# A change to a kernel

A Trainium2 kernel in raw Bass. Each change is traced through the code before it is run; then its result is given, and at the end why.

## The inputs

From the reference program:

~~~python
D_MODEL = 1024
BATCH = 1
SEQ = 512
DEPTH = 1
D_MIX = D_MODEL
GDN_HEADS = 4
GDN_DK = 128
GDN_DV = 128
GDN_QK = GDN_HEADS * GDN_DK
GDN_V = GDN_HEADS * GDN_DV
GDN_CONV = 4
GDN_CHUNK = 64
CF_CH = D_MIX - GDN_V
CF_KERNEL = 31
N_EXPERTS = 32
TOP_K = 4
D_FF = D_MODEL
SWIGLU_LIMIT = 7.0
SWIGLU_ALPHA = 1.702
MOE_BLOCK = 128
NORM_EPS = 1e-6
OFF_Q = 0
OFF_K = OFF_Q + GDN_QK
OFF_V = OFF_K + GDN_QK
OFF_Z = OFF_V + GDN_V
OFF_B = OFF_Z + GDN_V
OFF_A = OFF_B + GDN_HEADS
OFF_CF = OFF_A + GDN_HEADS
IN_COLS = OFF_CF + 2 * CF_CH
kernel_name = "hybrid_gdn_conformer_moe_block"
_drawn_inputs = setup_inputs
def setup_inputs(seed: int = 0) -> dict:
    key = jax.random.key(seed)
    ks = jax.random.split(key, 20)
    f32 = jnp.float32
    nrm = lambda k, shape, sc: jax.random.normal(k, shape, f32) * sc
    return {
        "x": jax.random.normal(ks[0], (BATCH, SEQ, D_MODEL), f32),
        "attn_norm_w": 1.0 + nrm(ks[1], (DEPTH, D_MODEL), 0.02),
        "w_in": nrm(ks[2], (DEPTH, D_MODEL, IN_COLS), D_MODEL ** -0.5),
        "gdn_conv_w": nrm(ks[3], (DEPTH, GDN_CONV, 2 * GDN_QK + GDN_V), GDN_CONV ** -0.5),
        "gdn_a_log": jnp.log(jax.random.uniform(ks[4], (DEPTH, GDN_HEADS), f32, 1.0, 16.0)),
        "gdn_dt_bias": nrm(ks[5], (DEPTH, GDN_HEADS), 0.1),
        "gdn_norm_w": 1.0 + nrm(ks[6], (DEPTH, GDN_DV), 0.02),
        "cf_dw_w": nrm(ks[7], (DEPTH, CF_KERNEL, CF_CH), CF_KERNEL ** -0.5),
        "cf_dw_b": nrm(ks[8], (DEPTH, CF_CH), 0.02),
        "cf_ln_w": 1.0 + nrm(ks[9], (DEPTH, CF_CH), 0.02),
        "cf_ln_b": nrm(ks[10], (DEPTH, CF_CH), 0.02),
        "w_out": nrm(ks[11], (DEPTH, D_MIX, D_MODEL), D_MIX ** -0.5),
        "ffn_norm_w": 1.0 + nrm(ks[12], (DEPTH, D_MODEL), 0.02),
        "w_router": nrm(ks[13], (DEPTH, D_MODEL, N_EXPERTS), D_MODEL ** -0.5),
        "b_router": nrm(ks[14], (DEPTH, N_EXPERTS), 0.01),
        "w_gate_up": nrm(ks[15], (DEPTH, N_EXPERTS, D_MODEL, 2 * D_FF), D_MODEL ** -0.5),
        "b_gate_up": nrm(ks[16], (DEPTH, N_EXPERTS, 2 * D_FF), 0.02),
        "w_down": nrm(ks[17], (DEPTH, N_EXPERTS, D_FF, D_MODEL), D_FF ** -0.5),
        "b_down": nrm(ks[18], (DEPTH, N_EXPERTS, D_MODEL), 0.02),
        "final_norm_w": 1.0 + nrm(ks[19], (D_MODEL,), 0.02),
    }
def setup_inputs(seed=0):
    import zlib
    import numpy as np
    out = dict(_drawn_inputs(seed))
    spreads = {}
    factors = {'gdn_dt_bias': 4.383, 'b_gate_up': 5.714, 'b_down': 6.606, 'final_norm_w': 2.831}
    for name, (base, spread) in spreads.items():
        noise = np.random.default_rng([zlib.crc32(name.encode()), seed]).standard_normal(out[name].shape)
        drawn = base * np.exp(spread * noise) if base else spread * noise
        out[name] = __import__('jax').numpy.asarray(drawn.astype(out[name].dtype))
    for name, factor in factors.items():
        out[name] = (out[name] * factor).astype(out[name].dtype)
    return out
~~~

## The kernel

This version passes the check below. Parts that the changes do not touch are left out, as marked.

~~~python
from contextlib import ExitStack
import concourse.bass as bass
from concourse import mybir
F32 = mybir.dt.float32
I32 = mybir.dt.int32
BF16 = mybir.dt.bfloat16
ALU = mybir.AluOpType
ACT = mybir.ActivationFunctionType
AX_X = mybir.AxisListType.X
P = 128
CHUNK = 64
TOP_K = 4
# ... lines 13 to 19 left out
def block_kernel(nc, x, attn_norm_w, w_in, gdn_conv_w, gdn_a_log, gdn_dt_bias, gdn_norm_w, cf_dw_w, cf_dw_b,
                 cf_ln_w, cf_ln_b, w_out, ffn_norm_w, w_router, b_router, w_gate_up, b_gate_up, w_down,
                 b_down, final_norm_w, out):
    _, SEQ, D = x.shape
# ... lines 24 to 27 left out
    TAPS = cf_dw_w.shape[1]
# ... lines 29 to 32 left out
    CT = CF // P
# ... lines 34 to 36 left out
    PAD = TAPS - 1
# ... lines 38 to 40 left out
    SLOT = 2 * D
# ... lines 42 to 47 left out
    wout = w_out[0].rearrange("(c p) n -> p c n", p=P)
    with ExitStack() as ctx:
        def sb(name, cols, dt=F32):
            return ctx.enter_context(nc.sbuf_tensor(name, [P, cols], dt))
        def sem(name):
            return ctx.enter_context(nc.semaphore(name))
        ring = sb("ring", 8 * SLOT)
        dslots = sb("dslots", 4 * SLOT)
        rows = sb("rows", T * D)
        hbuf = sb("hbuf", T * D)
        wq = sb("wq", 8 * 512)
        qkbuf = sb("qkbuf", 2 * 2 * SEQ)
        vbuf = sb("vbuf", SEQ)
        intra = sb("intra", H * SEQ)
        zrows = sb("zrows", T * QK)
        convbuf = sb("convbuf", 2 * (SEQ + CONV - 1) + 2 * SEQ)
        sqbuf = sb("sqbuf", 2 * SEQ)
        kbg = sb("kbg", SEQ)
        ffnw = sb("ffnw", D)
        consts = sb("consts", 17 * P)
        small = sb("small", 2048)
        slot_no = sb("slot_no", GROUPS * P, BF16)
        idx = sb("idx", STAGES * GROUPS, I32)
        idx_in, idx_out = sb("idx_in", GROUPS, I32), sb("idx_out", GROUPS, I32)
        n_iter = sb("n_iter", 1, I32)
        left = sb("left", ROUNDS_MAX * E + 2, I32)
        spare = sb("spare", 4 * H)
        count16 = sb("count16", 2 * P, BF16)
        tri16, ones16 = count16[:, 0:P], count16[:, P:2 * P]
        def view(t, start, *dims):
            n = 1
            for d in dims:
                n *= d
            v = t[:, start:start + n]
            names = "abcd"[:len(dims)]
            if len(dims) > 1:
                v = v.rearrange(f"p ({' '.join(names)}) -> p {' '.join(names)}",
                                **{names[i]: dims[i] for i in range(1, len(dims))})
            return v
        xr = view(rows, 0, T, D)
        ktail = view(rows, 0, H, T, P)
        uval = view(rows, H * SEQ, H, T, P)
        hT = view(hbuf, 0, KC, SEQ)
        x2 = view(hbuf, 0, T, D)
        wqT = view(wq, 0, H, 2 * T, P)
        bgu_rows = wq[0:E, 0:2 * D]
        ubuf = view(dslots, 0, CT, SEQ + PAD)
        o0 = CT * (SEQ + PAD)
        cacc = view(dslots, o0, CT, SEQ)
        o0 += CT * SEQ
        Am, X, XT, Pm, DT, Dm = (view(dslots, o0 + i * SEQ, T, P) for i in range(6))
        o0 += 6 * SEQ
        assert o0 <= 4 * SLOT
        xn = view(convbuf, 0, 2, D)
        zero_rows = intra[:, 0:D]
        thbuf = convbuf[:, 2 * (SEQ + CONV - 1):]
        o0 = 2 * D
        onehot = rows[:, o0:o0 + T * GROUPS * P // 2].bitcast(BF16)
        o0 += T * GROUPS * P // 2
        tg = rows[:, o0:o0 + T * E * 3].bitcast(BF16)
        qT = [qkbuf[:, 2 * SEQ * i:2 * SEQ * i + SEQ] for i in range(2)]
        kT = [qkbuf[:, 2 * SEQ * i + SEQ:2 * SEQ * (i + 1)] for i in range(2)]
        xnT = [view(qkbuf, D * i, KC, P) for i in range(2)]
        vT = vbuf[:, :]
        intraT = view(intra, 0, H, T, P)
        zr = view(zrows, 0, T, QK)
        kbgv = view(kbg, 0, T, P)
        preb = [convbuf[:, i * (SEQ + CONV - 1):(i + 1) * (SEQ + CONV - 1)] for i in range(2)]
        th = [thbuf[:, i * SEQ:(i + 1) * SEQ] for i in range(2)]
        sq = [sqbuf[:, i * SEQ:(i + 1) * SEQ] for i in range(2)]
        (ident, ones, triu, blk, half0, half1, strict, trif) = (consts[:, i * P:(i + 1) * P] for i in range(8))
        LEVELS = [1, 2, 4, 8, 16, 32]
        lmask = {s: consts[:, (8 + i) * P:(9 + i) * P] for i, s in enumerate(LEVELS)}
        lmask1t = consts[:, 16 * P:17 * P]
        epst = consts[:, 14 * P:14 * P + 1]
        zero1 = consts[:, 14 * P + 1:14 * P + 2]
        one1 = consts[:, 14 * P + 2:14 * P + 3]
        iota_e = consts[:, 14 * P + 32:14 * P + 64]
        thr = consts[:, 14 * P + 64:14 * P + 64 + ROUNDS_MAX - 1]
        slotbase = consts[:, 15 * P:15 * P + GROUPS]
        jcol = consts[:, 15 * P + 4:15 * P + 5]
        tokp = consts[:, 15 * P + 5:15 * P + 6]
        off = [0]
        def take(*dims):
            n = 1
            for d in dims:
                n *= d
            v = view(small, off[0], *dims)
            off[0] += n
            return v
        PT = take(CT, 52)
        bgu = take(2 * KC, E)
        wab = take(KC, 2 * H)
        ssx, rstdx = take(T), take(T)
        dtb, nA, bro = take(H), take(H), take(E)
        thb, beta, betah, ya, ym, ye, yl, gg = (take(T, H) for _ in range(8))
        gc, eg, ge, kts = (take(T, H) for _ in range(4))
        gtB = take(2, TH)
        rso, rsl = take(H), take(H)
        ss2, rstd2 = take(T), take(T)
        lg = take(E)
        m8, e4, pr4, sums = take(8), take(TOP_K), take(TOP_K), take(2)
        pos = take(T, E)
        slot_gate = take(STAGES, GROUPS)
# ... lines 152 to 160 left out
        osb = [view(dslots, CT * (SEQ + PAD) + CT * SEQ + i * SEQ, H, P) for i in range(2)]
        osq = view(dslots, CT * (SEQ + PAD) + CT * SEQ + 2 * SEQ, H, P)
        mixT = [view(dslots, CT * (SEQ + PAD) + CT * SEQ + (3 + i) * SEQ, H, P) for i in range(2)]
        normrow = view(dslots, CT * (SEQ + PAD) + CT * SEQ + 5 * SEQ, P)
# ... lines 165 to 196 left out
        params_turned, params_ready, bias_turned, bias_ready = (sem(n) for n in (
            "params_turned", "params_ready", "bias_turned", "bias_ready"))
# ... lines 199 to 203 left out
        proj_done, proj_act, proj_dve = (sem(n) for n in ("proj_done", "proj_act", "proj_dve"))
# ... lines 205 to 209 left out
            "diff_ready", "dec_ready", "dmask_ready", "egb_ready"))
        a_ready, in_ready, kv_ready, qd_ready = (sem(n) for n in ("a_ready", "in_ready", "kv_ready", "qd_ready"))
        p_done, p_ready, xx_done, xx_ready = (sem(n) for n in ("p_done", "p_ready", "xx_done", "xx_ready"))
        uw_done, uw_ready = sem("uw_done"), sem("uw_ready")
        cacc_ready, mean_done, xc_ready, csq_ready, var_done, crs_ready, cy_ready, cth_ready, cmix_ready = (
            sem(n) for n in ("cacc_ready", "mean_done", "xc_ready", "csq_ready", "var_done", "crs_ready",
                             "cy_ready", "cth_ready", "cmix_ready"))
        ws_done, vn_ready, su_done, s_ready, o_done, o_copied = (sem(n) for n in (
            "ws_done", "vn_ready", "su_done", "s_ready", "o_done", "o_copied"))
        osq_ready, oss_ready, ors_ready, mix_ready, mix_turned, mixT_ready = (sem(n) for n in (
            "osq_ready", "oss_ready", "ors_ready", "mix_ready", "mix_turned", "mixT_ready"))
        op_done, x2_ready, rstd2_ready, xn_ready, xn_turned, xnT_ready = (sem(n) for n in (
            "op_done", "x2_ready", "rstd2_ready", "xn_ready", "xn_turned", "xnT_ready"))
        lgT_done, lgT_copied, lg_done, mx_ready, ex_ready, gate_ready = (sem(n) for n in (
            "lgT_done", "lgT_copied", "lg_done", "mx_ready", "ex_ready", "gate_ready"))
        pos_done, route_ready = sem("pos_done"), sem("route_ready")
        gt_done, gt_copied, bd_done, acc_ready = (sem(n) for n in ("gt_done", "gt_copied", "bd_done", "acc_ready"))
        hot_ready, idx_done, idx_ready, gathered, xt_done, xt_ready = (sem(n) for n in (
            "hot_ready", "idx_done", "idx_ready", "gathered", "xt_done", "xt_ready"))
        gu_used, hid_ready, ht_done, g2_ready, sg_ready, act_ready = (sem(n) for n in (
            "gu_used", "hid_ready", "ht_done", "g2_ready", "sg_ready", "act_ready"))
        d_used, y_ready, scattered = sem("d_used"), sem("y_ready"), sem("scattered")
        fss_ready, fin_ready, pool_step, landed = (sem(n) for n in ("fss_ready", "fin_ready", "pool_step",
                                                                    "landed"))
        half_read, router_ready, rows_known = sem("half_read"), sem("router_ready"), sem("rows_known")
        class Own:
            def __init__(self, eng, s):
                self.eng, self.s, self.n = eng, s, 0
            def mark(self, ins):
                ins.then_inc(self.s, 1)
                self.n += 1
            def settle(self):
                self.eng.wait_ge(self.s, self.n)
        TILES = [("cf", i // 2, i % 2) for i in range(2 * CT)]
        TILES += [("qkv", i // 3, i % 3) for i in range(3 * H)]
        TILES += [("z", t, 0) for t in range(T)]
        NT = len(TILES)
        Q0 = 2 * CT
        Z0 = Q0 + 3 * H
        CF_A, CF_B = OFF_CF, OFF_CF + CF
        UNITS = [CF_A, CF_B, CF_A + 256, CF_B + 256, 0, QK, 2 * QK, 256, QK + 256, 2 * QK + 256]
        UNIT_OF = {}
        for i in range(2 * CT):
            UNIT_OF[i] = (2 * (i // 4) + i % 2, (i // 2) % 2)
        for i in range(3 * H):
            UNIT_OF[Q0 + i] = (4 + 3 * (i // 6) + i % 3, (i // 3) % 2)
        NU = len(UNITS) + 2
        LAST_TILE = {}
        for i, (u, _) in UNIT_OF.items():
            LAST_TILE[u] = max(LAST_TILE.get(u, 0), i)
# ... lines 260 to 265 stand in the diff
                return None, []
            h, k = divmod(s - Q0 - 4, 3)
            a = sum(PER_SLOT[:k])
            return h, list(range(a, a + PER_SLOT[k]))
        def unit_ap(u):
            return view(ring, (u % 8) * SLOT, KC, 256) if u < NU - 2 else view(ring, (u % 8) * SLOT, 4, 512)
        def tokens_left(engine, i):
            return engine.value_load(left[0:1, bass.ds(i, 1)], min_val=0, max_val=SEQ)
        def visits_less_two(engine):
            return engine.value_load(n_iter[0:1, 0:1], min_val=E - 2, max_val=E * ROUNDS_MAX - 2)
        def bank_of(s):
            return bank[s % 3]
        PAIRS = [(bank[0], bank[1]), (bank[2], bank[7])]
        block = ctx.enter_context(nc.Block())
        @block.sync
        def _(sp):
            sp.dma_start(xr[:, 0, :], x2d[0:P, :]).then_inc(x_in[0], 16)
            for i, v in enumerate((cf_dw_b, cf_ln_w, cf_ln_b)):
                sp.dma_start(prow[TAPS + i:TAPS + i + 1, :], v).then_inc(param_in, 16)
            sp.dma_start(prow[34:46, :], gdn_conv_w[0].rearrange("w (s c) -> (w s) c", s=3)).then_inc(param_in, 16)
            sp.dma_start(prow[46:48, :], attn_norm_w.rearrange("o (r c) -> (o r) c", r=2)).then_inc(param_in, 16)
            sp.dma_start(prow[48:50, :], ffn_norm_w.rearrange("o (r c) -> (o r) c", r=2)).then_inc(param_in, 16)
            for t in range(1, T):
                sp.dma_start(xr[:, t, :], x2d[t * P:(t + 1) * P, :]).then_inc(x_in[t], 16)
            for u in range(NU):
                if u >= 8:
                    sp.wait_ge(proj_done, LAST_TILE[u - 8] + 1)
                if u < NU - 2:
                    src = win[:, :, UNITS[u]:UNITS[u] + 256]
                else:
                    c = 4 * (u - NU + 2)
                    src = win[:, c:c + 4, OFF_Z:OFF_Z + QK]
                sp.dma_start(unit_ap(u), src).then_inc(slot_in[u % 8], 16)
            for i in range(4):
                sp.wait_ge(proj_done, LAST_TILE[4 + i] + 1)
                sp.dma_start(view(ring, (4 + i) * SLOT, 2, D), wout[:, 2 * i:2 * i + 2, :]).then_inc(
                    slot_in[4 + i], 16)
            def gate_up(i, c):
                e = i % E
                sp.dma_start(view(ring, c * SLOT, SLOT), w_gate_up[0, e, c * P:(c + 1) * P, :]).then_inc(
                    slot_in[c], 16)
            def down(i, u):
                e = i % E
                sp.dma_start(view(dslots, u * SLOT, 2, D),
                             w_down[0, e, 2 * u * P:(2 * u + 2) * P, :].rearrange("(c p) n -> p c n", p=P)
                             ).then_inc(slot_in[8 + u], 16)
            sp.wait_ge(proj_done, NT)
            for t in range(T):
                sp.dma_start(x2[:, t, :], x2d[t * P:(t + 1) * P, :]).then_inc(xres_in[t], 16)
            for c in range(KC):
# ... lines 316 to 350 left out
        def _(pool):
# ... lines 352 to 367 left out
            pool.wait_ge(zeros_ready, 1)
            pool.dma_start(xn_dram[SEQ:NR_ROWS, :], zero_rows).then_inc(zero_out, 16)
            pool.dma_start(acc_dram[SEQ:NR_ROWS, :], zero_rows).then_inc(zero_out, 16)
            two = lambda v: v.rearrange("p (i w) -> p i w", i=2)
            sel(triu, [[1, P]], 0, -1)
            sel(two(triu), [[-CHUNK, 2], [0, CHUNK]], 0, 1)
            sel(two(blk), [[-CHUNK, 2], [0, CHUNK]], 0, 1)
            sel(two(blk), [[CHUNK, 2], [0, CHUNK]], CHUNK - 1, -1)
            sel(half0, [[0, P]], CHUNK - 1, -1)
            sel(half1, [[0, P]], -CHUNK, 1)
            sel(strict, [[-1, P]], -1, 1)
            sel(two(strict), [[CHUNK, 2], [0, CHUNK]], CHUNK - 1, -1)
            sel(trif, [[1, P]], 0, -1)
            for s in LEVELS:
                n = P // (2 * s)
                v = lmask[s].rearrange("p (i w) -> p i w", i=n)
                sel(v, [[-2 * s, n], [0, 2 * s]], 0, 1)
                sel(v, [[2 * s, n], [0, 2 * s]], s - 1, -1)
                sel(v, [[0, n], [1, 2 * s]], -s, 0)
            v = lmask1t.rearrange("p (i w) -> p i w", w=2)
            sel(v, [[2, P // 2], [0, 2]], 1, -1)
            sel(v, [[-2, P // 2], [0, 2]], -1, 1)
            sel(v, [[0, P // 2], [-1, 2]], 0, 0)
            own.mark(nc.gpsimd.iota(iota_e, pattern=[[1, E]], base=0, channel_multiplier=0,
                                    allow_small_or_imprecise_dtypes=True))
            own.mark(nc.gpsimd.iota(thr, pattern=[[CAP, ROUNDS_MAX - 1]], base=CAP, channel_multiplier=0,
                                    allow_small_or_imprecise_dtypes=True))
            own.mark(nc.gpsimd.iota(tokp, pattern=[[0, 1]], base=0, channel_multiplier=1,
                                    allow_small_or_imprecise_dtypes=True))
            own.mark(nc.gpsimd.iota(view(slot_no, 0, GROUPS, 4, GROUP),
                                    pattern=[[GROUP, GROUPS], [0, 4], [1, GROUP]], base=0, channel_multiplier=0,
                                    allow_small_or_imprecise_dtypes=True))
            for j in range(4):
                a = GROUP * j
                own.settle()
                own.mark(nc.gpsimd.iota(slotbase[a:a + GROUP, :], pattern=[[GROUP, GROUPS]], base=SEQ,
                                        channel_multiplier=1, allow_small_or_imprecise_dtypes=True))
                own.mark(nc.gpsimd.memset(jcol[a:a + GROUP, :], float(j)))
            own.settle()
            nc.gpsimd.memset(ubuf[:, :, 0:PAD], 0.0).then_inc(masks_ready, 1)
            def square(h, part):
                n = 2 * h + part
                pool.wait_ge(silu_ready, 3 * h + part + 1)
                if n >= 2:
                    pool.wait_ge(norm_ready, n - 1)
                src = (qT, kT)[part][h % 2]
                nc.gpsimd.tensor_tensor(sq[n % 2], src, src, ALU.mult).then_inc(sq_ready, 1)
            def mask_decays(h):
                bc = lambda m: m.rearrange("p (o c) -> p o c", o=1).to_broadcast([P, T, P])
                pool.wait_ge(dec_ready, 2 * h + 1)
# ... lines 418 to 424 stand in the diff
                    mask_decays(h)
# ... lines 426 to 431 stand in the diff
                    csq_ready, 1)
            for t in range(T):
                pool.wait_ge(o_copied, 2 * t + 2)
                if t >= 1:
                    pool.wait_ge(oss_ready, t)
                nc.gpsimd.tensor_tensor(osq, osb[t % 2], osb[t % 2], ALU.mult).then_inc(osq_ready, 1)
            for t in range(T):
                pool.wait_ge(xn_ready, t + 1)
                pool.dma_start(xn_dram[t * P:(t + 1) * P, :], xn[:, t % 2, :]).then_inc(xn_out[t % 2], 16)
            for i in range(2):
                pool.wait_ge(xn_out[i], 16 * T // 2)
            pool.wait_ge(zero_out, 32)
            def fetch_rows(now, stage, copies):
                nc.gpsimd.tensor_copy(now[:, :], idx[:, bass.ds(stage * GROUPS, GROUPS)]).then_inc(rows_known, 1)
                pool.wait_ge(rows_known, copies)
                pool.sem_inc(pool_step, 1)
            def gather(g):
                pool.indirect_dma_start(out=xg[:, g, :], out_offset=None, in_=xn_q,
                                        in_offset=bass.IndirectOffsetOnAxis(ap=idx_in[:, g:g + 1], axis=0),
                                        bounds_check=None).then_inc(gathered, 16)
            def scatter(g):
                pool.indirect_dma_start(out=acc_q,
                                        out_offset=bass.IndirectOffsetOnAxis(ap=idx_out[:, g:g + 1], axis=0),
                                        in_=yb[:, g, :], in_offset=None,
                                        compute_op=ALU.add).then_inc(scattered, 16)
            def idle(k, done):
                pool.dma_start(spare[0:1, k * H:(k + 1) * H], gdn_dt_bias[0:1, :]).then_inc(done, 16)
            def full_or_idle(i, full, empty):
                tokens = tokens_left(pool, i)
                with pool.If(tokens > 2 * GROUP):
                    full(2)
                    with pool.If(tokens > 3 * GROUP):
                        full(3)
                    with pool.Else():
                        empty(3)
                with pool.Else():
                    empty(2)
                    empty(3)
            pool.wait_ge(idx_ready, 1)
            fetch_rows(idx_in, 0, 1)
            for g in range(GROUPS):
                gather(g)
            pool.wait_ge(idx_ready, 2)
            pool.wait_ge(xt_done, 1)
            fetch_rows(idx_in, 1, 2)
            for g in range(GROUPS):
                gather(g)
            for t in range(T):
                pool.wait_ge(acc_ready, t + 1)
# ... lines 481 to 484 left out
            pool.sem_inc(landed, 1)
# ... lines 486 to 490 left out
            with pool.Fori(1, m + 2) as i:
                pool.wait_ge(idx_ready, i + 3)
                pool.wait_ge(xt_done, i + 2)
                pool.sem_inc(pool_step, 1)
# ... lines 495 to 499 left out
                pool.sem_inc(pool_step, 1)
# ... lines 501 to 505 left out
                pool.sem_inc(landed, 1)
            pool.wait_ge(y_ready, m + 3)
            pool.sem_inc(pool_step, 1)
# ... lines 509 to 514 left out
        def _(act):
# ... lines 516 to 518 left out
            act.dma_start(prow[0:TAPS, :], cf_dw_w[0]).then_inc(param_in, 16)
# ... lines 520 to 535 left out
            act.wait_ge(params_ready, 1)
            for c in range(0, KC, 2):
                act.wait_ge(x_turned, c + 1)
                A(hT[:, c, :], bank[c][:, :], ACT.Copy, scale=PT[:, c % CT, 46 + c // CT:47 + c // CT]
# ... lines 540 to 556 left out
            def tile_copy(s):
                kind, a, b = TILES[s]
                if kind == "cf":
                    if b == 1:
                        act.wait_ge(proj_done, s + 1)
                        if a >= 2:
                            act.wait_ge(proj_dve, a - 1)
# ... lines 564 to 572 left out
                else:
                    act.wait_ge(proj_done, s + 1)
                    act.wait_ge(silu_ready, 3 * H)
                    if a >= 1:
                        act.wait_ge(proj_dve, CT + a)
                    A(th[1], bank_of(s)[:, :], ACT.Tanh, scale=0.5).then_inc(proj_act, 1)
            def tile_tanh(s):
# ... lines 580 to 587 left out
                if i == 0:
                    act.wait_ge(proj_dve, CT)
# ... lines 590 to 641 left out
            def o_copy(n):
                t, f = divmod(n, 2)
# ... lines 644 to 682 left out
            for n in range(2 * T):
# ... lines 684 to 687 left out
                if n == 3:
                    for j in range(CT):
                        act.wait_ge(cy_ready, j + 1)
                        own.mark(A(cacc[:, j, :], cacc[:, j, :], ACT.Identity, scale=PT[:, j, 32:33],
                                   bias=PT[:, j, 33:34]))
                    for j in range(CT):
                        act.wait_ge(act_self, own.n - CT + j + 1)
                        A(ubuf[:, j, 0:SEQ], cacc[:, j, :], ACT.Tanh).then_inc(cth_ready, 1)
# ... lines 696 to 739 left out
            act.sem_inc(y_ready, 1)
# ... lines 741 to 768 left out
        def _(dve):
            own = Own(dve, dve_self)
            V = nc.vector
            bcm = lambda m: m.rearrange("p (o c) -> p o c", o=1).to_broadcast([P, T, P])
            dve.wait_ge(params_turned, 1)
            own.mark(V.tensor_copy(PT[:, :, 0:50], view(bank[3], 0, CT, 64)[:, :, 0:50]))
            own.settle()
            own.mark(V.tensor_scalar(PT[:, :, 0:TAPS], PT[:, :, 0:TAPS], 0.5, None, ALU.mult))
            own.mark(V.tensor_scalar(PT[:, :, 32:34], PT[:, :, 32:34], 0.5, None, ALU.mult))
            own.settle()
            dve.sem_inc(params_ready, 1)
            for t in range(T):
                dve.wait_ge(rstdx_ready, t + 1)
                V.tensor_scalar(xr[:, t, :], xr[:, t, :], rstdx[:, t:t + 1], None, ALU.mult).then_inc(xs_ready, 1)
            for c in range(1, KC, 2):
                dve.wait_ge(x_turned, c + 1)
                V.tensor_scalar(hT[:, c, :], bank[c][:, :], PT[:, c % CT, 46 + c // CT:47 + c // CT], None,
                                ALU.mult).then_inc(h_dve, 1)
            dve.wait_ge(ab_turned, 1)
            dve.wait_ge(gate_in, 48)
            own.mark(V.tensor_tensor(ym, view(bank[4], 0, T, 2 * H)[:, :, H:2 * H],
                                     dtb.rearrange("p (o h) -> p o h", o=1).to_broadcast([P, T, H]), ALU.add))
            own.settle()
            V.scalar_tensor_tensor(out=ya, in0=ym, scalar=-1.0, in1=ym, op0=ALU.mult, op1=ALU.max
                                   ).then_inc(ab_dve, 1)
            dve.wait_ge(ab_act, 1)
            own.mark(V.tensor_scalar(beta, thb, 0.5, 0.5, ALU.mult, ALU.add))
            own.mark(V.tensor_scalar(ym, ym, 0.0, None, ALU.max))
            own.settle()
            own.mark(V.tensor_scalar(betah, beta, 0.5, None, ALU.mult))
            dve.wait_ge(ab_act, 2)
            own.mark(V.tensor_tensor(ym, ym, yl, ALU.add))
            own.settle()
            V.scalar_tensor_tensor(out=gg, in0=ym, scalar=-1.0,
                                   in1=nA.rearrange("p (o h) -> p o h", o=1).to_broadcast([P, T, H]),
                                   op0=ALU.mult, op1=ALU.mult).then_inc(g_ready, 1)
            dve.wait_ge(gsum_done, 1)
            own.mark(V.tensor_copy(gc, view(bank[4], 64, T, H)))
            own.settle()
            own.mark(V.tensor_tensor(kts, view(bank[4], 96, T, H), gc, ALU.subtract))
            own.settle()
            dve.sem_inc(gc_ready, 1)
            dve.wait_ge(ab_act, 3)
            V.tensor_tensor(ge, beta, eg, ALU.mult).then_inc(ga_ready, 1)
            def cf_value(j):
                dve.wait_ge(proj_act, j + 1)
                V.scalar_tensor_tensor(out=ubuf[:, j, PAD:], in0=th[j % 2], scalar=1.0,
                                       in1=bank_of(2 * j)[:, :], op0=ALU.add, op1=ALU.mult
                                       ).then_inc(proj_dve, 1)
            tap_at = [0]
# ... lines 819 to 825 stand in the diff
                        own.mark(V.tensor_scalar(cacc[:, j, :], ubuf[:, j, 0:SEQ], PT[:, j, 0:1],
                                                 PT[:, j, TAPS:TAPS + 1], ALU.mult, ALU.add))
                    else:
                        own.settle()
                        own.mark(V.scalar_tensor_tensor(out=cacc[:, j, :], in0=ubuf[:, j, k:k + SEQ],
                                                        scalar=PT[:, j, k:k + 1], in1=cacc[:, j, :],
                                                        op0=ALU.mult, op1=ALU.add))
                    tap_at[0] += 1
                    if k == TAPS - 1:
                        own.settle()
                        dve.sem_inc(cacc_ready, 1)
            def conv4(s):
                kind, h, b = TILES[s]
                if kind != "qkv":
                    return
                i = 3 * h + b
                dst = (qT[h % 2], kT[h % 2], vT)[b]
                dve.wait_ge(proj_act, CT + i + 1)
                if b < 2 and h >= 2:
                    dve.wait_ge(qk_done, h - 1)
                    dve.wait_ge(kv_turned, h - 1)
                if b == 2 and h >= 1:
                    dve.wait_ge(kv_turned, h)
                w = lambda k: PT[:, h, 34 + 3 * k + b:35 + 3 * k + b]
                own.mark(V.tensor_scalar(dst, preb[i % 2][:, 0:SEQ], w(0), None, ALU.mult))
                for k in range(1, CONV):
                    own.settle()
                    ins = V.scalar_tensor_tensor(out=dst, in0=preb[i % 2][:, k:k + SEQ], scalar=w(k), in1=dst,
                                                 op0=ALU.mult, op1=ALU.add)
                    if k < CONV - 1:
                        own.mark(ins)
                ins.then_inc(conv_ready, 1)
            def silu(s):
                kind, h, b = TILES[s]
                if kind == "z":
                    dve.wait_ge(proj_act, CT + 3 * H + h + 1)
                    V.scalar_tensor_tensor(out=zr[:, h, :], in0=th[1], scalar=1.0, in1=bank_of(s)[:, :],
                                           op0=ALU.add, op1=ALU.mult).then_inc(proj_dve, 1)
                if kind != "qkv":
                    return
                i = 3 * h + b
                dst = (qT[h % 2], kT[h % 2], vT)[b]
                dve.wait_ge(tanh_ready, i + 1)
                V.scalar_tensor_tensor(out=dst, in0=th[1], scalar=1.0, in1=dst, op0=ALU.add,
                                       op1=ALU.mult).then_inc(silu_ready, 1)
            def norm(s):
                kind, h, b = TILES[s]
                if kind != "qkv" or b == 2:
                    return
# ... lines 875 to 888 left out
            def gdn(h, k):
# ... lines 890 to 899 left out
                if k == 1:
# ... lines 901 to 909 left out
                    dve.sem_inc(qd_ready, 1)
                if k == 2:
# ... lines 912 to 919 left out
                    dve.wait_ge(qk_done, h + 1)
                    if h == 0:
                        dve.wait_ge(zero_out, 32)
                    V.tensor_tensor(intraT[:, h, :, :], view(bank[6], 0, T, P), DT, ALU.mult
                                    ).then_inc(in_ready, 1)
                    dve.wait_ge(a_ready, h + 1)
                    own.mark(V.tensor_tensor(X, Am, bcm(lmask1t), ALU.mult))
                    own.settle()
                    V.scalar_tensor_tensor(out=X, in0=X, scalar=-1.0, in1=bcm(ident), op0=ALU.mult,
                                           op1=ALU.add).then_inc(xx_ready, 1)
                    dve.wait_ge(xx_ready, XX_STEPS * h + 1)
                    V.transpose(XT[:, :, :], X[:, :, :]).then_inc(xx_ready, 1)
                if k == 3:
                    dve.wait_ge(kv_turned, h + 1)
                    bct = lambda v: v[:, :, h:h + 1].to_broadcast([P, T, P])
                    own.mark(V.tensor_tensor(kbgv, view(bank[3], 0, T, P), bct(ge), ALU.mult))
                    own.mark(V.tensor_tensor(ktail[:, h, :, :], view(bank[3], 0, T, P), bct(kts), ALU.mult))
                    own.mark(V.tensor_tensor(uval[:, h, :, :], view(bank[4], 0, T, P), bct(betah), ALU.mult))
                    own.settle()
                    dve.sem_inc(kv_ready, 1)
                if 5 <= k < 15:
                    s = LEVELS[1 + (k - 5) // 2]
                    if k % 2 == 1:
                        level(h, s)
                    else:
                        level_x(h, s)
            dve.wait_ge(masks_ready, 1)
            own.mark(V.tensor_copy(tri16, trif))
            own.mark(V.tensor_copy(ones16, ones))
            for s in range(NT + 1):
                h, steps = gdn_of(s)
                p = s - 1
                if 1 <= s <= 2 * CT and s % 2 == 0:
                    cf_value(s // 2 - 1)
                jobs = []
                tap = lambda n: (lambda: taps(n, CT - 1 if s >= Q0 else (s - 2) // 2))
                if p >= 0:
                    jobs += [tap(2) if p >= Z0 else lambda: conv4(p), lambda: None, lambda: silu(p)]
                if s >= 2:
                    if 0 in steps:
                        steps = [0, 1, 2, 3]
                        jobs = [jobs[0], lambda: None, lambda: None, jobs[2], lambda: norm(s - 2), tap(1)]
                    elif steps:
                        jobs[1] = tap(1)
                        jobs += [tap(1), tap(1), lambda: norm(s - 2), tap(3)]
                    else:
                        jobs += [tap(4), lambda: norm(s - 2), tap(3)]
                for n in range(max(len(steps), len(jobs))):
                    if n < len(steps):
# ... lines 969 to 975 stand in the diff
                for j in range(CT):
                    V.scalar_tensor_tensor(out=cacc[:, j, :], in0=bank[1][:, :], scalar=-1.0 / CF,
                                           in1=cacc[:, j, :], op0=ALU.mult, op1=ALU.add).then_inc(xc_ready, 1)
            def router_scale():
                dve.wait_ge(wr_in, 48)
                for r in range(2):
                    ins = V.tensor_tensor(router[:, CT * r:CT * (r + 1), :], router[:, CT * r:CT * (r + 1), :],
                                          PT[:, :, 48 + r:49 + r].to_broadcast([P, CT, E]), ALU.mult)
                ins.then_inc(router_ready, 1)
            def conf_scale():
                dve.wait_ge(crs_ready, 1)
                for j in range(CT):
                    dve.wait_ge(csq_ready, j + 1)
                    V.tensor_tensor(cacc[:, j, :], cacc[:, j, :], vbuf[:, :], ALU.mult).then_inc(cy_ready, 1)
            def conf_silu():
                for j in range(CT):
                    dve.wait_ge(cth_ready, j + 1)
                    V.scalar_tensor_tensor(out=cacc[:, j, :], in0=ubuf[:, j, 0:SEQ], scalar=1.0,
                                           in1=cacc[:, j, :], op0=ALU.add, op1=ALU.mult).then_inc(cmix_ready, 1)
            def z_weight():
                dve.wait_ge(late_in, 16)
                dve.wait_ge(proj_dve, CT + T)
                for t in range(T):
                    zt = zr[:, t, :].rearrange("p (h c) -> p h c", h=H)
                    own.mark(V.scalar_tensor_tensor(
                        out=zt, in0=zt, scalar=0.5,
                        in1=normrow.rearrange("p (o c) -> p o c", o=1).to_broadcast([P, H, P]),
                        op0=ALU.mult, op1=ALU.mult))
            def rec(n):
                t, f = divmod(n, 2)
                b = CHUNK * f
                if n == 0:
                    dve.wait_ge(su_done, 1)
                    V.tensor_copy(S, view(bank[5], 0, H, P)).then_inc(s_ready, H)
                    return
                dve.wait_ge(ws_done, n)
                V.tensor_tensor(vn[b:b + CHUNK, :, :], uval[b:b + CHUNK, :, t, :],
                                view(bank[3 + n % 2], 0, H, P)[b:b + CHUNK, :, :], ALU.subtract
                                ).then_inc(vn_ready, 1)
                dve.wait_ge(su_done, n + 1)
                for h in range(H):
                    V.scalar_tensor_tensor(out=S[:, h, :], in0=S[:, h, :],
                                           scalar=gtB[:, f, t * H + h:t * H + h + 1],
                                           in1=view(bank[5], 0, H, P)[:, h, :], op0=ALU.mult,
                                           op1=ALU.add).then_inc(s_ready, 1)
            def gated(t):
                dve.wait_ge(osq_ready, t + 1)
                V.tensor_reduce(rso, osq, AX_X, ALU.add).then_inc(oss_ready, 1)
                dve.wait_ge(ors_ready, t + 1)
# ... lines 1025 to 1030 left out
            def residual(t):
# ... lines 1032 to 1034 left out
                own.mark(V.tensor_tensor(x2[:, t, 0:HALF], pair[0][:, :], x2[:, t, 0:HALF], ALU.add))
                own.mark(V.tensor_tensor(x2[:, t, HALF:D], pair[1][:, :], x2[:, t, HALF:D], ALU.add))
                own.settle()
                dve.sem_inc(x2_ready, 1)
# ... lines 1039 to 1047 left out
            def route(t):
                dve.wait_ge(lg_done, t + 1)
                own.mark(V.tensor_reduce(lg, bank[6][:, 0:P].rearrange("p (j e) -> p e j", j=4), AX_X,
                                         ALU.add))
                own.settle()
                own.mark(V.scalar_tensor_tensor(out=lg, in0=lg, scalar=rstd2[:, t:t + 1], in1=bro, op0=ALU.mult,
                                                op1=ALU.add))
# ... lines 1055 to 1060 left out
                dve.sem_inc(mx_ready, 1)
# ... lines 1062 to 1068 left out
                for k in range(1, TOP_K):
# ... lines 1070 to 1072 left out
                    own.mark(V.tensor_tensor(Gm[:, t, :], Gm[:, t, :], lg, ALU.add))
# ... lines 1074 to 1128 left out
            own.mark(V.tensor_scalar(pos, pos, -1.0, None, ALU.add))
# ... lines 1130 to 1135 left out
            def lower(e):
                V.tensor_scalar(pos[:, :, bass.ds(e, 1)], pos[:, :, bass.ds(e, 1)], float(-CAP), None,
                                ALU.add).then_inc(hot_ready, 1)
            gates = slot_gate.rearrange("p s g -> p (s g)")
            STEPS_IDX = 7
            def numbers(base, stage):
# ... lines 1142 to 1149 left out
                mk(V.tensor_reduce(tix[:, 1, :], ps[:, :, 0:2], AX_X, ALU.add))
                dve.wait_ge(s, c)
                mk(V.tensor_reduce(gates[:, bass.ds(stage * GROUPS, GROUPS)], ps[:, :, 3:6], AX_X, ALU.add))
                mk(V.tensor_tensor(tix[:, 2, :], tix[:, 1, :], tix[:, 0, :], ALU.subtract))
                dve.wait_ge(s, c)
                mk(V.tensor_tensor(tix[:, 3, :], tix[:, 2, :], slotbase, ALU.add))
                dve.wait_ge(s, c)
                mk(V.tensor_scalar(tix[:, 0, :], tix[:, 3, :], 4.0, jcol[:, 0:1], ALU.mult, ALU.add))
# ... lines 1158 to 1160 left out
                dve.sem_inc(idx_ready, 1)
# ... lines 1162 to 1171 left out
            own.mark(V.tensor_reduce(rnd[:, 7:8], rnd[:, 1:1 + ROUNDS_MAX - 1], AX_X, ALU.add))
            own.settle()
            own.mark(V.tensor_scalar(n_iter[:, 0:1], rnd[:, 7:8], float(E), float(E - 2), ALU.mult, ALU.add))
            for r in range(ROUNDS_MAX):
                own.settle()
                own.mark(V.tensor_scalar(leftf, cnt, float(-r * CAP), 0.0, ALU.add, ALU.max))
# ... lines 1178 to 1181 left out
            dve.sem_inc(route_ready, 1)
# ... lines 1183 to 1191 left out
            for t in range(T):
                dve.wait_ge(bd_done, t + 1)
                V.tensor_tensor(x2[:, t, 0:HALF], bank[4][:, :], x2[:, t, 0:HALF], ALU.add)
                V.tensor_tensor(x2[:, t, HALF:D], bank[5][:, :], x2[:, t, HALF:D], ALU.add
# ... lines 1196 to 1203 left out
            def act_part(e, visit, base):
# ... lines 1205 to 1213 left out
                for g in range(GROUPS):
                    V.tensor_tensor(four(g2[:, g, :, :]), four(src[g]), bias(0), ALU.add).then_inc(s, 1)
                c = c + GROUPS
                dve.wait_ge(s, c)
                dve.sem_inc(half_read, 1)
                V.tensor_scalar(g2, g2, LIMIT, None, ALU.min).then_inc(g2_ready, 1)
                dve.wait_ge(ht_done, visit * 2)
                for g in range(GROUPS):
                    V.tensor_tensor(four(u2[:, g, :, :]), four(src[g]), bias(1), ALU.add).then_inc(s, 1)
                c = c + GROUPS
                dve.wait_ge(s, c)
                dve.sem_inc(half_read, 1)
# ... lines 1226 to 1233 left out
                V.scalar_tensor_tensor(out=flat(actT), in0=flat(u2), scalar=1.0, in1=flat(g2), op0=ALU.add,
# ... lines 1235 to 1255 left out
        def _(pe):
# ... lines 1257 to 1263 left out
            for t in range(T):
                pe.wait_ge(xs_ready, t + 1)
                if t == 0:
                    pe.wait_ge(params_ready, 1)
# ... lines 1268 to 1298 left out
            def free_bank(s):
# ... lines 1300 to 1303 left out
                if kind == "cf":
                    pe.wait_ge(proj_dve, a + 1)
                elif kind == "qkv":
                    pe.wait_ge(proj_act, CT + 3 * a + b + 1)
                else:
                    pe.wait_ge(proj_dve, CT + a + 1)
# ... lines 1310 to 1325 left out
            def ssum(i):
                h, b = divmod(i, 3)
# ... lines 1328 to 1414 left out
            def conf_mean():
                pe.wait_ge(cacc_ready, CT)
                pe.wait_ge(proj_dve, CT + T)
                for j in range(CT):
                    ins = M(bank[1][:, :], ones, cacc[:, j, :], start=(j == 0), stop=(j == CT - 1))
                ins.then_inc(mean_done, 1)
            def conf_var():
                pe.wait_ge(csq_ready, CT)
                for j in range(CT):
                    ins = M(bank[0][:, :], ones, ubuf[:, j, 0:SEQ], start=(j == 0), stop=(j == CT - 1))
# ... lines 1425 to 1433 left out
            def su(n):
                t, f = divmod(n, 2)
# ... lines 1436 to 1460 left out
            def outp(t, k0, k1):
                pair = PAIRS[t % 2]
                for k in range(k0, k1):
                    kc, half = divmod(k, 2)
# ... lines 1465 to 1474 left out
                    lhs = mixT[t % 2][:, c, :] if c < H else cacc[:, c - H, t * P:(t + 1) * P]
# ... lines 1476 to 1588 left out
            pe.sem_inc(d_used, 4)
# ... lines 1590 to 1634 left out
            def down_mm(u, g, last):
                w = view(ring if last else dslots, u * SLOT, 2, D)
# ... lines 1637 to 1711 left out
~~~

## The check

Each version is built for the chip and then run in the instruction-level simulator with its race detector on. The run must end, and the outputs must be finite and agree with the reference within bounds. A version can fail by a data race, a semaphore race, a deadlock, NaN or inf, wrong values, a read of memory that it has not written, or a refusal by the build. The simulator fills memory that was never written with NaN and refuses most reads of bytes that still belong to an earlier tile.

## Change 1, to the kernel above

~~~diff
--- before.py
+++ after.py
@@ -260,6 +260,7 @@
         LAST_TILE[NU - 2] = LAST_TILE[NU - 1] = NT - 1
         GDN_STEPS = 16
         XX_STEPS = 2 * len(LEVELS) - 1
+        POOL_TILES = 2
         PER_SLOT = [5, 5, 6]
         def gdn_of(s):
             if s < Q0 + 4 or s >= Q0 + 4 + 3 * H:
@@ -418,7 +419,28 @@
                 nc.gpsimd.tensor_tensor(Dm, Dm, bc(strict), ALU.mult).then_inc(dmask_ready, 1)
                 pool.wait_ge(dec_ready, 2 * h + 2)
                 nc.gpsimd.tensor_tensor(DT, DT, bc(triu), ALU.mult).then_inc(dmask_ready, 1)
+            tap_at = [0]
+            def taps(n):
+                for _ in range(n):
+                    j, k = divmod(tap_at[0], TAPS)
+                    j += CT - POOL_TILES
+                    if j >= CT:
+                        return
+                    if k == 0:
+                        pool.wait_ge(proj_dve, j + 1)
+                        own.mark(nc.gpsimd.tensor_scalar(cacc[:, j, :], ubuf[:, j, 0:SEQ], PT[:, j, 0:1],
+                                                         PT[:, j, TAPS:TAPS + 1], ALU.mult, ALU.add))
+                    else:
+                        own.settle()
+                        own.mark(nc.gpsimd.scalar_tensor_tensor(
+                            out=cacc[:, j, :], in0=ubuf[:, j, k:k + SEQ], scalar=PT[:, j, k:k + 1],
+                            in1=cacc[:, j, :], op0=ALU.mult, op1=ALU.add))
+                    tap_at[0] += 1
+                    if k == TAPS - 1:
+                        own.settle()
+                        pool.sem_inc(cacc_ready, 1)
             pool.wait_ge(ga_ready, 1)
+            pool.wait_ge(params_ready, 1)
             for s in range(Q0, NT + 1):
                 h, steps = gdn_of(s)
                 if 0 in steps:
@@ -426,6 +448,10 @@
                 i = s - 1 - Q0
                 if 0 <= i < 3 * H and i % 3 < 2:
                     square(*divmod(i, 3))
+                    taps(3)
+                else:
+                    taps(5)
+            taps(POOL_TILES * TAPS)
             pool.wait_ge(xc_ready, CT)
             for j in range(CT):
                 nc.gpsimd.tensor_tensor(ubuf[:, j, 0:SEQ], cacc[:, j, :], cacc[:, j, :], ALU.mult).then_inc(
@@ -819,7 +845,7 @@
             def taps(n, j_max):
                 for _ in range(n):
                     j, k = divmod(tap_at[0], TAPS)
-                    if j > j_max or j >= CT:
+                    if j > j_max or j >= CT - POOL_TILES:
                         return
                     if k == 0:
                         dve.wait_ge(proj_dve, j + 1)
@@ -969,7 +995,7 @@
                         gdn(h, steps[n])
                     if n < len(jobs):
                         jobs[n]()
-            while tap_at[0] < CT * TAPS:
+            while tap_at[0] < (CT - POOL_TILES) * TAPS:
                 taps(1, CT)
             def conf_center():
                 dve.wait_ge(mean_done, 1)
~~~

### Trace

1. The diff by hunk.
 - Hunk 1 adds `POOL_TILES = 2`.
 - Hunk 2 adds on GpSimd its own `tap_at`, a `taps(n)` that writes `cacc[:, j, :]` from `ubuf` and `PT` and increments `cacc_ready`, and a wait on `params_ready`.
 - Hunk 3 adds `taps(3)` or `taps(5)` to each trip of the pool loop, and a closing `taps(POOL_TILES * TAPS)`.
 - Hunk 4 stops VectorE's taps at `j >= CT - POOL_TILES`.
 - Hunk 5 shortens VectorE's closing `while` to `(CT - POOL_TILES) * TAPS`.
 - No buffer, bank or semaphore is created.

2. Constants. CF = 1024 - 512 = 512, so CT = 4. TAPS = 31, PAD = 30, Q0 = 8, Z0 = 20, NT = 24. VectorE keeps tiles 0 and 1, GpSimd takes tiles 2 and 3, and each engine has 62 taps. The four tiles are covered once each.

3. Pool loop by hand. `range(8, 25)` gives 17 trips.
 - At s=8, i=-1, so `taps(5)` does j=2, k=0 to 4.
 - At s=9, i=0, `square(0,0)` comes first, then k=5 to 7.
 - Eight trips carry squares (24 taps) and nine do not (45 taps). 69 exceeds 62, so the work ends inside the loop.
 - At count 62, `divmod` gives j=2, then `j += 2` makes 4, and `j >= CT` returns. The closing call does nothing.
 - The highest index is `ubuf[:, 3, 30:542]`, and a `ubuf` row has SEQ + PAD = 542 elements. The bound holds exactly.

4. VectorE loop. From s=2 the jobs take up to 7 taps a trip, and the 62 end near s=10. In the `while`, `taps(1, CT)` has j_max 4 and j at most 1, so every call advances. It terminates, and k=30 of each tile still reaches `cacc_ready`.

5. Is `ubuf` written before GpSimd reads it? The value part comes from `cf_value(j)`, which ends in `.then_inc(proj_dve, 1)`, and GpSimd waits for `proj_dve` at j+1, that is 3 and 4. VectorE increments that semaphore in the order j=0,1,2,3 and only then for z tiles, so 3 means tile 2 and 4 means tile 3.

6. Is the zero padding complete? The pool memset of `ubuf[:, :, 0:PAD]` increments `masks_ready`, not GpSimd's own semaphore, and GpSimd never waits for it directly. The Trainium skill (GPSIMD engine reference) says consecutive Pool instructions are no barrier between cores. The order comes by another route: VectorE runs `dve.wait_ge(masks_ready, 1)` before its loop, hence before every `cf_value`, and GpSimd waits on their increments. The chain memset, `masks_ready`, `cf_value`, `proj_dve`, first tap is complete.

7. Is `PT` ready? Columns 0 to 30 are halved and settled, and column 31 (bias) comes from the settled copy. Then VectorE runs `dve.sem_inc(params_ready, 1)`. The added `pool.wait_ge(params_ready, 1)` stands before the first tap. If `prow` shares bytes with `cacc` (its lines are left out), VectorE's copy of the turned parameters already followed `params_turned`, so the same wait places GpSimd after that transpose.

8. Chained taps. Tap k reads and rewrites `cacc[:, j, :]`. Every k > 0 starts with `own.settle()`, which waits for GpSimd's own count including tap k-1. The k=0 tap of tile 3 touches different rows from tile 2, and the settle at k=30 precedes it anyway. Squares between taps use other buffers and `sq_ready`, and the mask products use `Dm` and `DT`. No overlap.

9. `cacc_ready` now has two incrementing engines. Can the wait be met by the wrong increments? The printed wait is `pe.wait_ge(cacc_ready, CT)`, and CT = 4 is the total: two from VectorE after its settle, two from GpSimd after its own. It can only pass when all four have come, in any mixture. No partial wait is printed; PE lines 1328 to 1414 and most ACT lines are left out.

10. Later writers. `conf_center` rewrites `cacc` after `mean_done`, which follows all four tiles. GpSimd squares into `ubuf[:, j, 0:SEQ]` after `xc_ready` reaches 4, which follows VectorE's tap reads of tiles 0 and 1 and GpSimd's own settled reads. ACT's `cacc` and `ubuf` writes stand behind `cy_ready`. Bank 1 is still guarded by `proj_dve` at CT + T. `osb`, `osq` and `mixT` begin after `cacc` in `dslots`.

11. Can the extra waits close a cycle? At s=8 GpSimd needs `proj_dve` 3, from VectorE at s=6. Its 32nd tap needs 4, from VectorE at s=8. `mask_decays` first matters at s=12, so VectorE needs nothing from a GpSimd mask step to reach s=8. Squares wait for `silu_ready` and `norm_ready`, unchanged. GpSimd finishes its taps without waiting on `mean_done`. No cycle.

12. Removed settles on VectorE. Its former taps ran to about s=23 and each settled the own semaphore, which could have covered a neighbouring dependency. In the printed steps the dependencies carry their own waits: k=2 settles after `X` and waits on `xx_ready`, k=3 settles before `kv_ready`, `conv4` settles per tap, and `silu` waits on `tanh_ready`. Lines 875 to 909 with `level` and `norm` are left out, so the check extends no further.

13. Operand legality. All tap operands are fp32 in SBUF with partitions 0 to 127; none is in PSUM, which GpSimd cannot reach. The two pointer scalars share a dtype. The rows are element aligned. Whether GpSimd accepts `scalar_tensor_tensor` with a pointer scalar is the open point: the printed GpSimd code uses `tensor_tensor`, `tensor_copy`, `iota`, `memset`, and the Trainium skill does not say that this form is refused. It remains a risk, not a finding.

14. Values. Each tile keeps its order of taps, bias first and then 30 fused multiply-adds in fp32, so only the engine differs.

15. Weighing. No race, cycle or index error follows from the printed lines. The riskiest new access is GpSimd's read of the padding it cleared itself, closed by `dve.wait_ge(masks_ready, 1)` ahead of `cf_value` and `pool.wait_ge(proj_dve, j + 1)`. The shared `cacc_ready` is closed by a wait on its total. The remaining doubts are a build refusal of the GpSimd form and a hidden reliance on the removed settles. The forecast is a pass.

Verdict before the run: it passes the check (chance of passing: 62 in 100).

### Result

The version was refused by the build.

~~~text
ValueError: I-382: Engine Pool is invalid for TensorScalarPtr instruction. Must be DVE. A scalar_tensor_tensor runs only on the Vector engine (DVE), and the compiler refuses the program. Use nc.vector.scalar_tensor_tensor
  line 1735, in kernel: block_kernel(nc, *args)
  line 351, in block_kernel: @block.gpsimd
  line 453, in _: taps(5)
  line 435, in taps: own.mark(nc.gpsimd.scalar_tensor_tensor(
~~~

## Trying a fix

Step 13 of the trace left this point open: the message refuses `nc.gpsimd.scalar_tensor_tensor` on Pool as a `TensorScalarPtr` that must be on DVE. The `k == 0` `tensor_scalar` was already traced before that call, so a repair that keeps these taps on GpSimd can use a two-instruction tap and an fp32 scratch row.

~~~diff
--- before.py
+++ after.py
@@ -433,7 +433,9 @@
                     else:
                         own.settle()
-                        own.mark(nc.gpsimd.scalar_tensor_tensor(
-                            out=cacc[:, j, :], in0=ubuf[:, j, k:k + SEQ], scalar=PT[:, j, k:k + 1],
-                            in1=cacc[:, j, :], op0=ALU.mult, op1=ALU.add))
+                        prod = cacc[:, CT - 1, :] if j < CT - 1 else ubuf[:, j - 1, 0:SEQ]
+                        own.mark(nc.gpsimd.tensor_scalar(prod, ubuf[:, j, k:k + SEQ], PT[:, j, k:k + 1], None,
+                                                         ALU.mult))
+                        own.settle()
+                        own.mark(nc.gpsimd.tensor_tensor(cacc[:, j, :], prod, cacc[:, j, :], ALU.add))
                     tap_at[0] += 1
                     if k == TAPS - 1:
~~~

Both forms are ones Pool already traced. Tile 2 keeps products in `cacc[:, 3, :]`, unused until tile 3 starts; tile 3 keeps them in `ubuf[:, 2, 0:SEQ]`, whose taps have settled. Settles order product, sum and the next product, and no space is added. The risks are a left-out use of these rows, a later refusal of `tensor_scalar` with a pointer scalar, and a hidden dependence on VectorE's removed settles. They are small against the printed order. Chance of passing: 82 in 100.

The patched version passed the check.

The run confirms that the split tap builds and passes; the patched version was not run on a chip. The patch cures the fault and keeps `POOL_TILES = 2`. Each tap after k=0 gives up being one instruction and gains a second settle. "Both forms are ones Pool already traced" is too strong: the refused build stopped at s=8, before any `square`, so the printed `nc.gpsimd.tensor_tensor` calls stand only on the version before the change.

## Why change 1 failed

Legality depends on the engine for each instruction: the message reserves `scalar_tensor_tensor` for the Vector engine, whatever its operands and waits. Before the change, every printed call of that form, the taps included, was made through `V`, and that kept these lines legal. The rule does not reach every form with a pointer scalar: in the patched version GpSimd runs `tensor_scalar` with two of them at k=0 and with one in each later tap.

On a chip. The build refuses this version, so no program exists and nothing reaches a chip.

The trace in hindsight. Step 13 went wrong. It reached the right place and called "whether GpSimd accepts `scalar_tensor_tensor` with a pointer scalar" the open point, then let it weigh as a mere risk, and step 15 forecast a pass.

Its checks of dtype, memory and partitions could not settle the question. The doubt also named the pointer scalar, which the patched version shows is accepted in `tensor_scalar`.

The printed code gave a pointer. Every printed `scalar_tensor_tensor` before the change is called on `V`, while the printed GpSimd elementwise work uses `tensor_tensor` and `tensor_copy`. The change moved one of those calls unaltered from `V` to `nc.gpsimd`. This suggests the rule without proving it; the rule itself comes from the message.

Step 14 calls the taps "fused multiply-adds", a rounding claim that nothing cited supports. The counts in steps 2, 3 and 4 stand on recount.

To carry over. When work moves from the Vector engine to GpSimd, check each instruction's own engine rule before its operands and waits: `scalar_tensor_tensor` is refused there, while `tensor_scalar` with pointer scalars and `tensor_tensor` built in the patched version.
